# A change to a kernel

A Trainium2 kernel in Tile for eight cores. Each change is traced through the code before it is run; then its result is given, and at the end why.

## The inputs

From the reference program:

~~~python
D_MODEL = 1024
BATCH = 1
SEQ = 256
DEPTH = 1
D_MIX = D_MODEL
D_LRU = D_MIX // 2
N_LRU_BLOCKS = 8
LRU_BLOCK = D_LRU // N_LRU_BLOCKS
CONV_WIDTH = 4
RG_C = 8.0
N_HEADS = 8
HEAD_DIM = (D_MIX - D_LRU) // N_HEADS
D_ATTN = N_HEADS * HEAD_DIM
ROT_DIM = HEAD_DIM // 4
ROPE_THETA = 500000.0
MOBA_BLOCK = 256
MOBA_TOPK = 3
Q_CHUNK = 8
MEM_LEN = 256
N_XHEADS = 4
XHEAD_DIM = D_MODEL // N_XHEADS
N_GROUPS = 4
EXPERTS_PER_GROUP = 8
N_EXPERTS = N_GROUPS * EXPERTS_PER_GROUP
EXPERT_TOPK = 2
D_FF_EXPERT = D_MODEL // 2
MOE_ROWS = 128
D_IN = 2 * D_LRU + 3 * D_ATTN
EPS = 1e-6
kernel_name = 'hymba_rglru_moba_hmoe_block'
~~~

The reference program's inputs, by name, type and shape, before any split over the cores:

~~~text
x: bfloat16 [1, 256, 1024]
mem: bfloat16 [1, 256, 1024]
norm_mix: bfloat16 [1, 1024]
w_in: bfloat16 [1, 1024, 2560]
conv_w: bfloat16 [1, 4, 512]
conv_b: bfloat16 [1, 512]
w_rg: bfloat16 [1, 8, 64, 64]
b_rg: bfloat16 [1, 512]
w_ig: bfloat16 [1, 8, 64, 64]
b_ig: bfloat16 [1, 512]
lru_lambda: bfloat16 [1, 512]
norm_lru_out: bfloat16 [1, 512]
norm_attn_out: bfloat16 [1, 512]
w_out: bfloat16 [1, 1024, 1024]
norm_cross: bfloat16 [1, 1024]
norm_mem: bfloat16 [1, 1024]
w_xq: bfloat16 [1, 1024, 1024]
w_xkv: bfloat16 [1, 1024, 2048]
w_xo: bfloat16 [1, 1024, 1024]
norm_ffn: bfloat16 [1, 1024]
w_router_group: bfloat16 [1, 1024, 4]
b_router_group: bfloat16 [1, 4]
w_router_expert: bfloat16 [1, 1024, 32]
b_router_expert: bfloat16 [1, 32]
w_gate_up: bfloat16 [1, 32, 1024, 1024]
w_down: bfloat16 [1, 32, 512, 1024]
norm_final: bfloat16 [1024]
~~~

## The kernel

This version passes the check below.

~~~python
import numpy as np
import concourse.bass as bass
from concourse import mybir
from concourse.masks import make_identity
BF = mybir.dt.bfloat16
F16 = mybir.dt.float16
F32 = mybir.dt.float32
AF = mybir.ActivationFunctionType
OP = mybir.AluOpType
AX = mybir.AxisListType
EPS = 1e-6
ALL = ("core_a", "core_b", "hbm")
HEAD = ("core_a", "core_b")
CAP = 32
N0, N1, N2, N3 = 21, 6, 10, 5
def input_shard_spec():
    return {
        "conv_w": (None, None, ALL),
        "conv_b": (None, ALL),
        "w_rg": (None, ALL, None, None),
        "b_rg": (None, ALL),
        "w_ig": (None, ALL, None, None),
        "b_ig": (None, ALL),
        "lru_lambda": (None, ALL),
        "norm_lru_out": (None, ALL),
        "norm_attn_out": (None, ALL),
        "w_out": (None, None, HEAD),
        "norm_cross": (None, HEAD),
        "w_xq": (None, None, HEAD),
        "w_xo": (None, None, HEAD),
        "norm_ffn": (None, HEAD),
        "w_router_group": (None, HEAD, None),
        "w_router_expert": (None, HEAD, None),
        "w_gate_up": (None, ALL, None, None),
        "w_down": (None, ALL, None, None),
        "norm_final": (HEAD,),
    }
def _rope_tables():
    inv = 500000.0 ** (-np.arange(0, 16, 2, dtype=np.float32) / 16)
    ang = np.arange(256, dtype=np.float32)[:, None] * inv[None, :].astype(np.float32)
    c, s = np.cos(ang).T, np.sin(ang).T
    return np.concatenate([np.concatenate([c, c], 0), np.concatenate([-s, s], 0)], 1).astype(np.float32)
def kernel(tc, ins, outs):
    nc = tc.nc
    G8 = [list(range(8))]
    act, ts, tt, stt = nc.scalar.activation, nc.vector.tensor_scalar, nc.vector.tensor_tensor, nc.vector.scalar_tensor_tensor
    def dep(inst, on):
        tc.add_manual_dep(inst.ins, on.ins.name, mybir.DependencyInfo(mybir.DependencyClass.Sync, mybir.DependencyReason.DATA), reason="pace")
    def order(inst, on):
        tc.add_manual_dep(inst.ins, on.ins.name, mybir.DependencyInfo(mybir.DependencyClass.NoSync, mybir.DependencyReason.SCHED_ONLY), reason="order")
    ENG = {mybir.EngineType.PE, mybir.EngineType.Activation, mybir.EngineType.DVE, mybir.EngineType.SP}
    with tc.manual_schedule(engines=ENG), tc.tile_pool(name="sb", bufs=1) as sb, tc.tile_pool(name="psum", bufs=6, space=bass.MemoryType.PSUM) as pp, tc.tile_pool(name="psum2", bufs=2, space=bass.MemoryType.PSUM) as pp2:
        SHARE = {'P3': 't21', 'PA': 't21', 'kx': 't22', 'mask': 't22', 'R3': 't1', 'wk': 't1', 'wv': 't2', 'R5': 't2', 'xs': 't3', 'P6': 't3', 'xh': 't4', 'R6': 't4', 'P6b': 't8', 'R6b': 't1', 'xl': 't5', 'R2': 't5', 'mT': 't6', 'R7': 't6', 'mL': 't7', 'ot': 't7', 'W': 't8', 'P2': 't8', 'rope': 't9', 's1': 't9', 'rc': 't10', 'yb': 't10', 'junk2': 't10', 'junk3': 't9', 'dgx': 't20', 'dgm': 't20', 'Wsw': 't11', 'xsel': 't11', 'xp': 't12', 'hs': 't12', 'hb': 't13', 'r1': 't13', 'hT': 't14', 'r2': 't14', 'O': 't15', 'qT': 't15', 'kT': 't16', 'h2gT': 't16', 'wo': 't17', 'R4': 't17', 'ysq': 't18', 'h1gT': 't18'}
        def T(shape, dt, name):
            return sb.tile(shape, dt, name=name, tag=SHARE.get(name, name))
        def PS(dt=F32):
            return pp.tile([128, 512 if dt == F32 else 1024], dt, tag="ps", name="ps")
        def PK(dt=F32):
            return pp2.tile([128, 512 if dt == F32 else 1024], dt, tag="pk", name="pk")
        class InOrder:
            last = None
            def __getattr__(self, name):
                def call(*a, **k):
                    i = getattr(nc.gpsimd, name)(*a, **k)
                    if InOrder.last is not None:
                        order(i, InOrder.last)
                    InOrder.last = i
                    return i
                return call
        gp = InOrder()
        epst = T([128, 1], F32, "epst")
        nc.vector.memset(epst[:], EPS)
        xs = T([128, 2, 1024], BF, "xs")
        xv = ins["x"][0].rearrange("(h p) d -> p h d", p=128)
        nc.scalar.dma_start(out=xs[:, 0], in_=xv[:, 0])
        nc.scalar.dma_start(out=xs[:, 1], in_=xv[:, 1])
        gmr = T([128, 8], BF, "gmr")
        nc.scalar.dma_start(out=gmr[:], in_=ins["norm_mix"][0].rearrange("(p k) -> p k", p=128))
        prow = T([8, 128], BF, "prow")
        nc.vector.memset(prow[:], 0.0)
        wrib = T([64, 128], BF, "wrib")
        epst2 = T([128, 1], F32, "epst2")
        act(epst2[:], epst[:], AF.Square)
        nc.scalar.dma_start(out=wrib[:, 0:64], in_=ins["w_rg"][0, 0])
        nc.scalar.dma_start(out=wrib[:, 64:128], in_=ins["w_ig"][0, 0])
        pid = nc.sync.partition_id()
        onesb = T([128, 512], BF, "onesb")
        nc.vector.memset(onesb[:], 1.0)
        pls = pld = gp.dma_start
        ptt, pts = gp.tensor_tensor, gp.tensor_scalar
        lam = T([64, 1], BF, "lam")
        pls(out=lam[:], in_=ins["lru_lambda"][0].rearrange("(c o) -> c o", o=1))
        def ident(t):
            gp.memset(t[:], 0.0)
            gp.affine_select(out=t[:], in_=t[:], compare_op=OP.not_equal, fill=1.0, base=0, pattern=[[-1, 128]], channel_multiplier=1)
        idb = T([128, 128], BF, "idb")
        ident(idb)
        id32 = T([128, 128], F32, "id32")
        ident(id32)
        nhalf = T([128, 8], F32, "nhalf")
        gp.memset(nhalf[:], -0.5)
        W = T([128, 8, 320], BF, "W")
        i_w = []
        wj = ins["w_in"][0].rearrange("(p k) (j c) -> p (k j) c", p=128, j=5)
        for k in (0, 2, 4, 6):
            i_w.append(nc.sync.dma_start(out=W[:, k:k + 2].rearrange("p k (j c) -> p (k j) c", j=5), in_=wj[:, 5 * k:5 * k + 10, bass.ds(pid * 64, 64)]))
        pls(out=prow[6:7, 64:128], in_=ins["b_ig"][0:1, :])
        pls(out=prow[7:8, 0:64], in_=ins["norm_lru_out"][0:1, :])
        pls(out=prow[7:8, 64:128], in_=ins["norm_attn_out"][0:1, :])
        pls(out=prow[4:5, 0:64], in_=ins["conv_b"][0:1, :])
        pls(out=prow[6:7, 0:64], in_=ins["b_rg"][0:1, :])
        gmm = T([128, 8], BF, "gmm")
        rope = T([128, 512], F32, "rope")
        rt = nc.inline_tensor(_rope_tables(), name="ropetab")
        nc.vector.memset(rope[:, 0:256], 1.0)
        nc.vector.memset(rope[:, 256:512], 0.0)
        prow2 = T([4, 128], BF, "prow2")
        wr = T([128, 2, 36], BF, "wr")
        rb = T([128, 36], BF, "rb")
        gfrow = T([128, 256], BF, "gfrow")
        gzrow = T([128, 256], BF, "gzrow")
        ms = T([128, 2, 1024], BF, "ms")
        wk = T([128, 8, 256], BF, "wk")
        wv = T([128, 8, 256], BF, "wv")
        kvv = ins["w_xkv"][0].rearrange("(p k) c -> p k c", p=128)
        hd = (pid // 2) * 256
        wxo = T([128, 8, 256], BF, "wxo")
        wo = T([128, 2, 8, 256], BF, "wo")
        wov = ins["w_out"][0].rearrange("(h r p) c -> h p r c", h=2, p=64)
        wxq = T([128, 8, 256], BF, "wxq")
        wxqv = ins["w_xq"][0].rearrange("(k p) c -> p k c", p=128)
        wxov = ins["w_xo"][0].rearrange("(k p) c -> p k c", p=128)
        bulk = [(ms[:, h], ins["mem"][0, 128 * h:128 * h + 128, :]) for h in range(2)]
        bulk += [(wk[:, k:k + 4], kvv[:, k:k + 4, bass.ds(hd, 256)]) for k in (0, 4)]
        bulk += [(wv[:, k:k + 4], kvv[:, k:k + 4, bass.ds(hd + 1024, 256)]) for k in (0, 4)]
        bulk += [(wo[0:64, 0], wov[0]), (wo[64:128, 1], wov[1])]
        bulk += [(wxo[:, k:k + 4], wxov[:, k:k + 4]) for k in (0, 4)]
        bulk += [(wxq[:, k:k + 4], wxqv[:, k:k + 4]) for k in (0, 4)]
        wgu = [T([128, 8, 1024], BF, f"wgu{e}") for e in range(4)]
        wdn = [T([128, 4, 1024], BF, f"wdn{e}") for e in range(4)]
        for half in range(2):
            for e in range(4):
                v = ins["w_gate_up"][0, e].rearrange("(k p) f -> p k f", p=128)
                for k2 in range(0, 8, 2):
                    bulk.append((wgu[e][:, k2:k2 + 2, 512 * half:512 * half + 512], v[:, k2:k2 + 2, 512 * half:512 * half + 512]))
        for k in (0, 2):
            for n in range(2):
                for e in range(4):
                    v = ins["w_down"][0, e].rearrange("(k p) f -> p k f", p=128)
                    bulk.append((wdn[e][:, k:k + 2, 512 * n:512 * n + 512], v[:, k:k + 2, 512 * n:512 * n + 512]))
        prev = list(i_w)
        bulk = iter(bulk)
        def load(n, after=None):
            for j in range(n):
                x = next(bulk, None)
                if x is None:
                    return
                d = nc.sync.dma_start(out=x[0], in_=x[1])
                if after is not None and j == 0:
                    dep(d, after)
                dep(d, prev[-7] if len(prev) > 55 else prev[-4])
                prev.append(d)
        load(1)
        nc.sync.dma_start(out=prow[0:4, 0:64], in_=ins["conv_w"][0])
        load(1)
        nc.sync.dma_start(out=rope[0:16, :], in_=rt[:, :])
        nc.sync.dma_start(out=rope[64:80, :], in_=rt[:, :])
        load(1)
        nc.sync.dma_start(out=gmm[:], in_=ins["norm_mem"][0].rearrange("(p k) -> p k", p=128))
        load(N0 - 3)
        ones32 = T([128, 128], F32, "ones32")
        nc.vector.memset(ones32[:], 1.0)
        blk2 = T([128, 2], F32, "blk2")
        nc.vector.memset(blk2[:], 0.0)
        nc.vector.memset(blk2[0:64, 0:1], 1.0)
        nc.vector.memset(blk2[64:128, 1:2], 1.0)
        Wsw = T([128, 8, 128], BF, "Wsw")
        nc.vector.memset(Wsw[:], 0.0)
        xp = T([64, 259], F32, "xp")
        nc.vector.memset(xp[:, 0:3], 0.0)
        PA = T([128, 8, 64], F32, "PA")
        PL = T([128, 8, 66], F32, "PL")
        PAb, PLb = (t[:].rearrange("p s f -> p (s f)").bitcast(BF).rearrange("p (s f) -> p s f", s=8) for t in (PA, PL))
        cm = T([128, 3], F32, "cm")
        nc.vector.memset(cm[:], 1.0)
        nc.vector.memset(cm[:, 1:2], 0.0)
        mk = T([128, 2], F32, "mk")
        pidv = nc.vector.partition_id()
        nc.vector.tensor_copy(mk[:], cm[:, bass.ds(pidv % 2, 2)])
        def rsqrt(out, ss, n, cols, tmp):
            gp.tensor_scalar(tmp, ss, 1.0 / n, EPS, OP.mult, OP.add)
            gp.tensor_tensor(out, tmp, nhalf[:, 0:cols], OP.pow)
        def warm2(n):
            for _ in range(n):
                nc.tensor.matmul(p_s[:], onesb[:, 0:128], onesb[:], start=True, stop=True)
        def warm(n, src, ncol=512):
            w = PK()
            for _ in range(n):
                nc.tensor.matmul(w[:, 0:ncol], onesb[:, 0:128], src, start=True, stop=True)
        warm(5, onesb[:])
        gmix32 = T([128, 8], F32, "gmix32")
        nc.vector.tensor_copy(gmix32[:], gmr[:])
        junk = T([128, 1024], BF, "junk")
        junk2 = T([128, 1024], BF, "junk2")
        ssx = T([128, 4], F32, "ssx")
        rsx = T([128, 2], F32, "rsx")
        e1 = T([64, 12], F32, "e1")
        xh = T([128, 8, 256], BF, "xh")
        xl = T([128, 8, 256], BF, "xl")
        dgx = T([128, 2, 128], F32, "dgx")
        act(junk[:], xs[:, 0], AF.Square, accum_out=ssx[:, 0:1])
        stt(junk2[:], xs[:, 1], 1.0, xs[:, 1], OP.mult, OP.mult, accum_out=ssx[:, 1:2])
        rsqrt(rsx[:], ssx[:, 0:2], 1024, 2, ssx[:, 2:4])
        for h in range(2):
            pts(dgx[:, h], id32[:], rsx[:, h:h + 1], None, OP.mult)
        gp.memset(e1[:, 11:12], -1.0)
        def split2(pt, k2, g32, hi, lo):
            for k in (k2, k2 + 1):
                act(hi[:, k], pt[:, 256 * (k - k2):256 * (k - k2) + 256], AF.Copy, scale=g32[:, k:k + 1])
            for k in (k2, k2 + 1):
                stt(lo[:, k], pt[:, 256 * (k - k2):256 * (k - k2) + 256], g32[:, k:k + 1], hi[:, k], OP.mult, OP.subtract)
        def tpose2(src, k2, pt):
            for k in range(2):
                for h in range(2):
                    nc.tensor.transpose(pt[:, 256 * k + 128 * h:256 * k + 128 * h + 128], src[:, h].rearrange("p (d k) -> p k d", k=8)[:, k2 + k], idb[:])
            return pt
        xpt = [PS(BF) for _ in range(4)]
        for h in range(2):
            for k in range(8):
                nc.tensor.transpose(xpt[k // 2][:, 256 * (k % 2) + 128 * h:256 * (k % 2) + 128 * h + 128], xs[:, h].rearrange("p (d k) -> p k d", k=8)[:, k], idb[:])
        for k in range(0, 8, 2):
            split2(xpt[k // 2], k, gmix32, xh, xl)
            if k == 0:
                stt(e1[:, 8:9], lam[:], -1.0, lam[:], OP.mult, OP.min)
            if k == 4:
                act(e1[:, 1:2], e1[:, 8:9], AF.Exp)
        p_lru, p_qk, p_sw, p_v, p_g = PS(), PS(), PS(), PS(), PS()
        bcx, p_pr = PK(), PK(BF)
        xhl = (xh, xl)
        def proj(dst, wt, k, i, first, last):
            nc.tensor.matmul(dst[:, 0:256], wt, xhl[i][:, k], start=first, stop=last)
        def pj(dst, c, k, i):
            proj(dst, W[:, k, c:c + 128], k, i, k == 0 and i == 0, k == 7 and i == 1)
        for k in range(8):
            pj(p_lru, 0, k, 0)
            if k < 6:
                pj(p_qk, 128, k, 0)
            if k:
                pj(p_lru, 0, k - 1, 1)
                if k < 6:
                    pj(p_qk, 128, k - 1, 1)
        nc.tensor.matmul(bcx[:, 0:256], ones32[:], dgx[:].rearrange("p h t -> p (h t)"), start=True, stop=True)
        nc.tensor.transpose(p_pr[:, 0:8], prow[:], idb[0:8, 0:8])
        pj(p_lru, 0, 7, 1)
        for k, i in ((6, 0), (7, 0), (5, 1), (6, 1), (7, 1)):
            pj(p_qk, 128, k, i)
        for b in (0, 64):
            act(Wsw[:, :, b:b + 8], W[:, :, 128 + b + 8:128 + b + 16], AF.Copy)
            act(Wsw[:, :, b + 8:b + 16], W[:, :, 128 + b:128 + b + 8], AF.Copy)
        pts(e1[:, 2:3], e1[:, 1:2], 2.0, None, OP.add)
        ptt(e1[:, 2:3], e1[:, 2:3], e1[:, 11:12], OP.pow)
        ptt(e1[:, 2:3], e1[:, 2:3], e1[:, 1:2], OP.mult)
        ptt(e1[:, 3:4], e1[:, 2:3], e1[:, 2:3], OP.mult)
        pts(e1[:, 4:5], e1[:, 3:4], 2.0 / 3, 2.0, OP.mult, OP.add)
        ptt(e1[:, 4:5], e1[:, 4:5], e1[:, 2:3], OP.mult)
        wri = T([64, 128], F32, "wri")
        gp.tensor_copy(wri[:], wrib[:])
        xc = T([64, 256], F32, "xc")
        for k in range(8):
            for i in range(2):
                proj(p_sw, Wsw[:, k], k, i, k == 0 and i == 0, k == 7 and i == 1)
        rbc = T([128, 256], F32, "rbc")
        act(rbc[:], bcx[:, 0:256], AF.Copy)
        rc = T([128, 512], F32, "rc")
        r1 = T([128, 256], F32, "r1")
        r2 = T([128, 256], F32, "r2")
        ptt(rc[:, 0:256], rope[:, 0:256], rbc[:], OP.mult)
        ptt(rc[:, 256:512], rope[:, 256:512], rbc[:], OP.mult)
        sp4 = T([64, 2], F32, "sp4")
        qT = T([64, 256], F32, "qT")
        kT = T([64, 256], F32, "kT")
        pts(e1[:, 7:8], lam[:], -1.0, 0.0, OP.mult, OP.max)
        ssm = T([128, 4], F32, "ssm")
        rsm = T([128, 2], F32, "rsm")
        act(e1[:, 5:6], e1[:, 4:5], AF.Tanh, scale=0.5)
        for h in range(2):
            act(junk[:], ms[:, h], AF.Square, accum_out=ssm[:, h:h + 1])
        prm = T([128, 8], F32, "prm")
        nc.vector.tensor_copy(prm[:], p_pr[:, 0:8])
        cw32, cb32 = prm[0:64, 0:4], prm[0:64, 4:5]
        gy = prm[:, 7:8]
        bri = T([128, 1], F32, "bri")
        pts(bri[:], prm[:, 6:7], 0.5, None, OP.mult)
        pts(e1[:, 3:4], e1[:, 3:4], -0.5, 0.5, OP.mult, OP.add)
        ptt(e1[:, 3:4], e1[:, 3:4], e1[:, 11:12], OP.pow)
        ptt(e1[:, 6:7], e1[:, 2:3], e1[:, 5:6], OP.subtract)
        ptt(e1[:, 6:7], e1[:, 6:7], e1[:, 3:4], OP.mult)
        ptt(e1[:, 4:5], e1[:, 4:5], e1[:, 6:7], OP.add)
        ptt(e1[:, 4:5], e1[:, 4:5], e1[:, 7:8], OP.add)
        pts(sp4[:, 1:2], e1[:, 4:5], -4.0, None, OP.mult)
        pts(sp4[:, 0:1], e1[:, 4:5], 4.0, None, OP.mult)
        mask = T([128, 3, 128], F32, "mask")
        gp.memset(mask[:], 0.0)
        for j in (0, 2):
            gp.affine_select(out=mask[:, j], in_=mask[:, j], pattern=[[-1, 128]], compare_op=OP.is_ge, fill=-1e30, base=0, channel_multiplier=1)
        tt(xp[:, 3:259], p_lru[0:64, 0:256], rbc[0:64], OP.mult)
        def conv(j):
            stt(xc[:], xp[:, j:j + 256], cw32[:, j:j + 1], xc[:], OP.mult, OP.add)
        ts(xc[:], xp[:, 0:256], cw32[:, 0:1], cb32, OP.mult, OP.add)
        tt(r1[:], p_qk[:, 0:256], rc[:, 0:256], OP.mult)
        for j in range(1, 4):
            conv(j)
        nc.tensor.matmul(p_g[:, 0:256], wri[:], xc[:], start=True, stop=True)
        pk = (PK(), PK())
        for _ in range(2):
            nc.tensor.matmul(pk[0][:], onesb[:, 0:128], onesb[:], start=True, stop=True)
        g = T([64, 256], F32, "g")
        tt(r2[:], p_sw[:, 0:256], rc[:, 256:512], OP.mult)
        tt(qT[:], r1[0:64], r2[0:64], OP.add)
        tt(kT[:], r1[64:128], r2[64:128], OP.add)
        tt(g[:], p_lru[64:128, 0:256], rbc[64:128], OP.mult)
        g2 = T([64, 256], F32, "g2")
        tt(g2[:], g[:], g[:], OP.mult)
        ts(g2[:], g2[:], 0.044715, 1.0, OP.mult, OP.add)
        tt(g2[:], g2[:], g[:], OP.mult)
        gmem32 = T([128, 8], F32, "gmem32")
        gp.tensor_copy(gmem32[:], gmm[:])
        rsqrt(rsm[:], ssm[:, 0:2], 1024, 2, ssm[:, 2:4])
        dgm = T([128, 2, 128], F32, "dgm")
        for h in range(2):
            pts(dgm[:, h], id32[:], rsm[:, h:h + 1], None, OP.mult)
        pld(out=prow2[0:2, :], in_=ins["norm_cross"][0].rearrange("(c p) -> c p", c=2))
        pld(out=prow2[2:4, :], in_=ins["norm_ffn"][0].rearrange("(c p) -> c p", c=2))
        gp.tensor_copy(wo[64:128, 0], wo[0:64, 0])
        gp.tensor_copy(wo[0:64, 1], wo[64:128, 1])
        p_s = PS()
        nc.tensor.matmul(p_s[:, 0:128], qT[:, 0:128], kT[:, 0:128], start=True, stop=True)
        nc.tensor.matmul(p_s[:, 128:384], qT[:, 128:256], kT[:], start=True, stop=True)
        for h in range(2):
            for k in range(8):
                for i, a in enumerate((xh, xl)):
                    nc.tensor.matmul(p_v[:, 64 * h:64 * h + 64], a[:, k, 128 * h:128 * h + 128], W[:, k, 256:320], start=(k == 0 and i == 0), stop=(k == 7 and i == 1))
        mpt = [PS(BF) for _ in range(4)]
        tpose2(ms, 0, mpt[0])
        tpose2(ms, 2, mpt[1])
        tr = T([64, 256], F32, "tr")
        ti = T([64, 256], F32, "ti")
        act(tr[:], p_g[0:64, 0:256], AF.Tanh, bias=bri[0:64], scale=0.5)
        act(ti[:], p_g[64:128, 0:256], AF.Tanh, bias=bri[64:128], scale=0.5)
        av = T([64, 256], F32, "av")
        th_ = T([64, 256], F32, "th_")
        act(av[:], tr[:], AF.Exp, bias=sp4[:, 1:2], scale=sp4[:, 1:2])
        act(th_[:], tr[:], AF.Tanh, bias=sp4[:, 0:1], scale=sp4[:, 0:1])
        act(g2[:], g2[:], AF.Tanh, scale=0.7978845608028654)
        sm = T([128, 384], F32, "sm")
        mx = T([128, 6], F32, "mx")
        dg = T([128, 2, 128], F32, "dg")
        a2 = T([64, 256], F32, "a2")
        v32 = T([128, 2, 64], F32, "v32")
        blks = ((0, 128), (128, 384))
        stt(sm[:], p_s[:, 0:384], 0.125, mask[:].rearrange("p a b -> p (a b)"), OP.mult, OP.add)
        for i, (a, b) in enumerate(blks):
            nc.vector.reduce_max(mx[:, i:i + 1], sm[:, a:b], AX.X, negate=True)
            act(sm[:, a:b], sm[:, a:b], AF.Exp, bias=mx[:, i:i + 1], accum_out=mx[:, 2 + i:3 + i])
        tt(a2[:], av[:], av[:], OP.mult)
        stt(a2[:], a2[:], 1.0, th_[:], OP.add, OP.mult)
        act(a2[:], a2[:], AF.Sqrt)
        for i in range(2):
            nc.vector.reciprocal(mx[:, 4 + i:5 + i], mx[:, 2 + i:3 + i])
            ts(dg[:, i], id32[:], mx[:, 4 + i:5 + i], None, OP.mult)
        stt(ti[:], ti[:], 1.0, xc[:], OP.add, OP.mult)
        for h in range(2):
            ts(v32[:, h], p_v[:, 64 * h:64 * h + 64], rsx[:, h:h + 1], None, OP.mult)
        stt(g2[:], g2[:], 1.0, g[:], OP.add, OP.mult)
        p_t = PS()
        for i in range(3):
            nc.tensor.matmul(p_t[:, 128 * i:128 * i + 128], sm[:, 128 * i:128 * i + 128], dg[:, min(i, 1)], start=True, stop=True)
        pT = T([128, 3, 128], F32, "pT")
        tpose2(ms, 4, mpt[2])
        tpose2(ms, 6, mpt[3])
        hs = T([64, 256], F32, "hs")
        nc.vector.tensor_copy(pT[:].rearrange("p a b -> p (a b)"), p_t[:, 0:384])
        stt(ti[:], ti[:], 0.5, a2[:], OP.mult, OP.mult)
        nc.vector.tensor_tensor_scan(hs[:], av[:], ti[:], 0.0, OP.mult, OP.add)
        p_y = PS()
        pyv = p_y[64:128]
        nc.tensor.matmul(pyv[:, 0:128], v32[:, 0], pT[:, 0], start=True, stop=True)
        nc.tensor.matmul(pyv[:, 128:256], v32[:, 0], pT[:, 1], start=True, stop=False)
        nc.tensor.matmul(pyv[:, 128:256], v32[:, 1], pT[:, 2], start=False, stop=True)
        ysq = T([128, 256], F32, "ysq")
        RA = T([128, 8, 64], F32, "RA")
        RL = T([128, 8, 66], F32, "RL")
        hv = lambda ap: ap.rearrange("p (h t) -> p h t", h=2)
        RAL = [t[:].rearrange("p r f -> p (r f)").bitcast(BF).rearrange("p (r f) -> p r f", r=8) for t in (RL, RA)]
        p_n = p_y[:, 256:260]
        mT = T([128, 8, 256], BF, "mT")
        mL = T([128, 8, 256], BF, "mL")
        def mhi(k):
            act(mT[:, k], mpt[k // 2][:, 256 * (k % 2):256 * (k % 2) + 256], AF.Copy, scale=gmem32[:, k:k + 1])
        def mlo(k):
            stt(mL[:, k], mpt[k // 2][:, 256 * (k % 2):256 * (k % 2) + 256], gmem32[:, k:k + 1], mT[:, k], OP.mult, OP.subtract)
        for k in range(4):
            mhi(k)
        for k in range(2):
            mlo(k)
        bcm = p_t
        nc.tensor.matmul(bcm[:, 0:256], ones32[:], dgm[:].rearrange("p h t -> p (h t)"), start=True, stop=True)
        def kmm(i, k):
            for b in range(2):
                nc.tensor.matmul(pk[b][:, 0:256], wk[:, k, 128 * b:128 * b + 128], (mT, mL)[i][:, k], start=(k == 0 and i == 0), stop=(k == 7 and i == 1))
        for k in range(4):
            kmm(0, k)
        act(PAb[64:128, 0:2], hv(pyv[:, 0:256]), AF.Copy, scale=gy[64:128])
        for k in (4, 5):
            mhi(k)
            kmm(0, k)
        Y = T([64, 256], F32, "Y")
        stt(PAb[0:64, 0:2], hv(pyv[:, 0:256]), gy[64:128], PAb[64:128, 0:2], OP.mult, OP.subtract)
        nc.scalar.copy(PAb[:, 2:4], PAb[:, 0:2])
        for q in (4, 6):
            gp.tensor_copy(PAb[:, q:q + 2], PAb[:, 0:2])
        act(ysq[64:128], pyv[:, 0:256], AF.Square)
        stt(Y[:], hs[:], 0.5, g2[:], OP.mult, OP.mult)
        mbc = T([128, 256], F32, "mbc")
        act(mbc[:], bcm[:, 0:256], AF.Copy)
        ts(PLb[0:64, 0:2, 0:128], hv(Y[:]), gy[0:64], None, OP.mult)
        act(ysq[0:64], Y[:], AF.Square)
        for k in (6, 7):
            mhi(k)
        stt(PLb[64:128, 0:2, 0:128], hv(Y[:]), gy[0:64], PLb[0:64, 0:2, 0:128], OP.mult, OP.subtract)
        for q in (2, 4):
            nc.vector.tensor_copy(PLb[:, q:q + 2, 0:128], PLb[:, 0:2, 0:128])
        gp.tensor_copy(PLb[:, 6:8, 0:128], PLb[:, 0:2, 0:128])
        for j in range(2):
            nc.tensor.matmul(p_n[:, 2 * j:2 * j + 2], ysq[:, 128 * j:128 * j + 128], blk2[:], start=True, stop=True)
        i_P1 = act(PL[:, :, 64:66].rearrange("p (q h) c -> p q h c", h=2), p_n[:, 0:4].rearrange("p (h c) -> p h c", h=2).unsqueeze(1).to_broadcast([128, 4, 2, 2]), AF.Copy)
        def exchange(dst, src, **pat):
            with tc.collective(replica_groups=G8, shared_outs=[dst[:]], sems=1) as cc:
                (r,) = cc.sems
                inc = cc.remote_dma_broadcast_einops(dst[:], src[:], remote_sem=r, **pat)
                cc.wait_inc(r, inc, acquire=[dst[:]])
        with tc.collective(replica_groups=G8, shared_outs=[RA[:], RL[:]], sems=2) as cc:
            ra, rl = cc.sems
            ia = cc.remote_dma_broadcast_einops(RA[:], PA[:], remote_sem=ra, rearrange="R p S f -> S p R f")
            il = cc.remote_dma_broadcast_einops(RL[:], PL[:], remote_sem=rl, rearrange="R p S f -> S p R f")
            cc.wait_inc(ra, ia, acquire=[RA[:]])
            cc.wait_inc(rl, il, acquire=[RL[:]])
        load(N1, i_P1)
        nc.sync.dma_start(out=wr[:, :, 0:4], in_=ins["w_router_group"][0].rearrange("(c p) e -> p c e", p=128))
        nc.sync.dma_start(out=wr[:, :, 4:36], in_=ins["w_router_expert"][0].rearrange("(c p) e -> p c e", p=128))
        nc.sync.dma_start(out=rb[:, 0:4], in_=ins["b_router_group"][0].partition_broadcast(128))
        nc.sync.dma_start(out=rb[:, 4:36], in_=ins["b_router_expert"][0].partition_broadcast(128))
        nc.sync.dma_start(out=gfrow[:], in_=ins["norm_ffn"][0].partition_broadcast(128))
        kx = T([128, 2, 256], F32, "kx")
        vx = T([128, 2, 256], F16, "vx")
        prm2 = T([128, 4], F32, "prm2")
        nc.tensor.matmul(p_t[:, 256:260], prow2[:], idb[0:4, 0:4], start=True, stop=True)
        for k in (2, 3):
            mlo(k)
        nc.vector.tensor_copy(prm2[:], p_t[:, 256:260])
        gc, gf = [prm2[:, c:c + 1] for c in (0, 1)], [prm2[:, c:c + 1] for c in (2, 3)]
        mlo(4)
        xown = T([128, 256], BF, "xown")
        nc.vector.tensor_copy(xown[:], xs[:].rearrange("p h d -> p (h d)")[:, bass.ds(pidv % 2 * 1024 + pidv // 2 * 256, 256)])
        ssy = T([128, 8], F32, "ssy")
        rsy = T([128, 4], F32, "rsy")
        nc.vector.reduce_sum(ssy[:, 0:2], RL[:, :, 64:66].rearrange("p r q -> p q r"), AX.X)
        act(ssy[:, 2:4], ssy[:, 0:2], AF.Sqrt, bias=epst[:], scale=1.0 / 512)
        nc.vector.reciprocal(rsy[:, 0:2], ssy[:, 2:4])
        h1 = T([128, 2, 128], F32, "h1")
        ss1 = T([128, 1], F32, "ss1")
        P2t = T([128, 8 * 129], F32, "P2")
        P2 = P2t[:].bitcast(BF).rearrange("p (a b f) -> p a b f", a=4, b=2)
        P2f = P2t[:].rearrange("p (a b f) -> p a b f", a=4, b=2)
        h1gT = T([128, 256], F32, "h1gT")
        pLA = [PS(), PS()]
        for k in (6, 7):
            kmm(0, k)
        kmm(1, 0)
        for a in (1, 0):
            for R in range(8):
                nc.tensor.matmul(pLA[a][:, 0:256], RAL[a][:, R, 0:128], wo[:, a, R, :], start=(R == 0), stop=(R == 7))
        p_h = [PS(), PS()]
        h1f = h1[:].rearrange("p a b -> p (a b)")
        stt(h1f, pLA[1][:, 0:256], rsy[:, 1:2], xown[:], OP.mult, OP.add)
        for c in range(2):
            stt(h1[:, c], pLA[0][:, 128 * c:128 * c + 128], rsy[:, 0:1], h1[:, c], OP.mult, OP.add)
            nc.tensor.transpose(p_h[c][:, 0:128], h1[:, c], id32[:])
        stt(junk[:, 0:256], h1f, 1.0, h1f, OP.mult, OP.mult, accum_out=ss1[:])
        P2c = P2[:, :, :, 0:256].rearrange("p a j (c i t) -> p a j c i t", c=2, i=2)
        for c in range(2):
            act(P2c[:, 0, :, c, 0], hv(p_h[c][:, 0:128]), AF.Copy, scale=gc[c])
            stt(P2c[:, 0, :, c, 1], hv(p_h[c][:, 0:128]), gc[c], P2c[:, 0, :, c, 0], OP.mult, OP.subtract)
        for k in (1, 2, 3, 4):
            kmm(1, k)
        for hh in range(2):
            for j in range(2):
                i_P2 = pts(P2f[64 * hh:64 * hh + 64, :, j, 128:129], ss1[64 * j:64 * j + 64].unsqueeze(1).to_broadcast([64, 4, 1]), mk[64 * j:64 * j + 64, hh:hh + 1], None, OP.mult)
        for c in range(2):
            sl = slice(128 * c, 128 * c + 128)
            nc.vector.tensor_copy(P2[:, 1, :, sl], P2[:, 0, :, sl])
            nc.scalar.copy(P2[:, 2, :, sl], P2[:, 0, :, sl])
            nc.vector.tensor_copy(P2[:, 3, :, sl], P2[:, 0, :, sl])
        for c in range(2):
            act(h1gT[:, 128 * c:128 * c + 128], p_h[c][:, 0:128], AF.Copy, scale=gf[c])
        pv = (PS(), PS())
        def vmm(i):
            for b in range(2):
                for k in range(8):
                    nc.tensor.matmul(pv[b][:, 0:256], (mT, mL)[i][:, k, 128 * b:128 * b + 128], wv[:, k, :], start=(k == 0 and i == 0), stop=(k == 7 and i == 1))
        vmm(0)
        for k in (5, 6, 7):
            mlo(k)
            kmm(1, k)
        R2t = T([128, 8 * 129], F32, "R2")
        R2f = R2t[:].rearrange("p (r f) -> p r f", r=8)
        R2 = R2t[:].bitcast(BF).rearrange("p (r f) -> p r f", r=8)
        P2s = P2t[:].rearrange("p (a f) -> p a f", a=8)
        exchange(R2f, P2s, rearrange="R p S f -> S p R f")
        load(N2, i_P2)
        act(e1[:, 0:1], e1[:, 1:2], AF.Exp)
        for b in range(2):
            tt(kx[:, b], pk[b][:, 0:256], mbc[:], OP.mult)
        p_q = (PS(), PS())
        for b in range(2):
            for q in range(4):
                for c in range(2):
                    for i in range(2):
                        nc.tensor.matmul(p_q[b][:, 0:128], wxq[:, 2 * q + c, 128 * b:128 * b + 128], R2[:, 2 * q:2 * q + 2, 128 * c + 64 * i:128 * c + 64 * i + 64], start=(q == 0 and c == 0 and i == 0), stop=(q == 3 and c == 1 and i == 1))
        qx = T([128, 2, 128], F32, "qx")
        ssq = T([128, 6], F32, "ssq")
        nc.vector.reduce_sum(ssq[:, 0:1], R2f[:, :, 128:129].rearrange("p r f -> p f r"), AX.X)
        rsqrt(ssq[:, 2:3], ssq[:, 0:1], 1024, 1, ssq[:, 1:2])
        gp.tensor_scalar(ssq[:, 3:4], ssq[:, 2:3], 1.0 / 16, None, OP.mult)
        p_x = PS()
        for b in range(2):
            (act(qx[:, b], p_q[b][:, 0:128], AF.Copy) if b == 0 else nc.vector.tensor_copy(qx[:, b], p_q[b][:, 0:128]))
        for b in range(2):
            nc.tensor.matmul(p_x[:, 0:256], qx[:, b], kx[:, b], start=(b == 0), stop=(b == 1))
        vmm(1)
        mxx = T([128, 4], F32, "mxx")
        nc.vector.reduce_max(mxx[:, 0:1], p_x[:, 0:256], AX.X, negate=True)
        tt(mxx[:, 1:2], mxx[:, 0:1], ssq[:, 3:4], OP.mult)
        nc.vector.tensor_scalar(vx[:, 0], pv[0][:, 0:256], rsm[:, 0:1], None, OP.mult)
        px = T([128, 256], F16, "px")
        act(px[:], p_x[:, 0:256], AF.Exp, bias=mxx[:, 1:2], scale=ssq[:, 3:4], accum_out=mxx[:, 2:3])
        nc.vector.reciprocal(mxx[:, 3:4], mxx[:, 2:3])
        act(vx[:, 1], pv[1][:, 0:256], AF.Copy, scale=rsm[:, 1:2])
        dgq = T([128, 128], F16, "dgq")
        ts(dgq[:], id32[:], mxx[:, 3:4], None, OP.mult)
        p_p = PS()
        for b in range(2):
            nc.tensor.matmul(p_p[:, 128 * b:128 * b + 128], px[:, 128 * b:128 * b + 128], dgq[:], start=True, stop=True)
        pn = T([128, 256], F16, "pn")
        nc.vector.tensor_copy(pn[:], p_p[:, 0:256])
        p_o = PS()
        for d in range(2):
            for b in range(2):
                nc.tensor.matmul(p_o[:, 128 * d:128 * d + 128], vx[:, b, 128 * d:128 * d + 128], pn[:, 128 * b:128 * b + 128], start=(b == 0), stop=(b == 1))
        P3 = T([128, 8, 2, 64], F16, "P3")
        act(P3[:, 0:2], p_o[:, 0:256].rearrange("p (b h t) -> p h b t", b=2, h=2), AF.Copy)
        nc.vector.tensor_copy(P3[:, 2:4], P3[:, 0:2])
        nc.scalar.copy(P3[:, 4:6], P3[:, 0:2])
        i_P3 = nc.vector.tensor_copy(P3[:, 6:8], P3[:, 0:2])
        R3 = T([128, 8, 2, 64], F16, "R3")
        exchange(R3, P3, rearrange="R p S b t -> S p R b t")
        load(N3, i_P3)
        warm(6, onesb[:])
        triu = T([128, 128], BF, "triu")
        gp.affine_select(out=triu[:], in_=onesb[:, 0:128], pattern=[[1, 128]], compare_op=OP.is_gt, fill=0.0, base=0, channel_multiplier=-1)
        iot = T([128, CAP], F32, "iot")
        gp.iota(iot[:], pattern=[[1, CAP]], base=0, channel_multiplier=0, allow_small_or_imprecise_dtypes=True)
        wr32 = T([128, 2, 36], F32, "wr32")
        gp.tensor_copy(wr32[:], wr[:])
        p_2T, p_2N = (PS(), PS()), PS()
        for k in range(8):
            for j in range(2):
                nc.tensor.matmul(p_2N[64 * j:64 * j + 64, 0:256], R3[:, k - k % 2 + j, k % 2], wxo[:, k, :], start=(k == 0), stop=(k == 7), tile_position=(0, 64 * j))
        for c in range(2):
            for k in range(8):
                nc.tensor.matmul(p_2T[c][:, 0:128], wxo[:, k, 128 * c:128 * c + 128], R3[:, k - k % 2:k - k % 2 + 2, k % 2], start=(k == 0), stop=(k == 7))
        h2gT = T([128, 256], F32, "h2gT")
        h2 = T([128, 2, 128], F32, "h2")
        h2f = h2[:].rearrange("p a b -> p (a b)")
        P4 = T([128, 37], F32, "P4")
        tt(h2f, p_2N[:, 0:256], h1f, OP.add)
        act(junk[:, 0:256], h2f, AF.Square, accum_out=P4[:, 36:37])
        for c in range(2):
            stt(h2gT[:, 128 * c:128 * c + 128], p_2T[c][:, 0:128], gf[c], h1gT[:, 128 * c:128 * c + 128], OP.mult, OP.add)
        p_r = PS()
        for c in range(2):
            nc.tensor.matmul(p_r[:, 0:36], h2gT[:, 128 * c:128 * c + 128], wr32[:, c], start=(c == 0), stop=(c == 1))
        warm(22, onesb[:])
        i_P4 = act(P4[:, 0:36], p_r[:, 0:36], AF.Copy)
        R4 = T([128, 8, 37], F32, "R4")
        P5 = T([128, 256], BF, "P5")
        tt(P5[:], h2f, gfrow[:], OP.mult)
        R5 = T([128, 8, 256], BF, "R5")
        load(100, i_P4)
        nc.sync.dma_start(out=gzrow[:], in_=ins["norm_final"][:].partition_broadcast(128))
        lg = T([128, 2, 37], F32, "lg")
        rs2 = T([128, 2, 2], F32, "rs2")
        R4v = R4[:].rearrange("p (q h) e -> p h e q", h=2)
        with tc.collective(replica_groups=G8, shared_outs=[R4[:], R5[:]], sems=2) as cc:
            r4, r5 = cc.sems
            i4 = cc.remote_dma_broadcast_einops(R4[:], P4[:], remote_sem=r4, repeat="R p f -> S p R f")
            i5 = cc.remote_dma_broadcast_einops(R5[:], P5[:], remote_sem=r5, repeat="R p f -> S p R f")
            cc.wait_inc(r4, i4, acquire=[R4[:]])
            nc.vector.reduce_sum(lg[:, :, 36:37], R4v[:, :, 36:37], AX.X)
            gp.tensor_scalar(rs2[:, :, 0:1], lg[:, :, 36:37], 1.0 / 1024, EPS, OP.mult, OP.add)
            gp.tensor_tensor(rs2[:, :, 1:2], rs2[:, :, 0:1], nhalf[:, 0:2].unsqueeze(2), OP.pow)
            order(cc.wait_inc(r5, i5, acquire=[R5[:]]), InOrder.last)
        for h in range(2):
            nc.vector.reduce_sum(lg[:, h, 0:36], R4v[:, h, 0:36], AX.X)
        L = T([128, 2, 36], F32, "L")
        for h in range(2):
            stt(L[:, h], lg[:, h, 0:36], rs2[:, h, 1:2], rb[:], OP.mult, OP.add)
        gl, el = L[:, :, 0:4], L[:, :, 4:36].rearrange("p h (g e) -> p h g e", g=4)
        bc = lambda ap, n: ap.to_broadcast([128, 2, n])
        rt_ = T([128, 2, 16], F32, "rt_")
        gd = T([128, 2, 4], F32, "gd")
        ge = T([128, 2, 4], F32, "ge")
        m1 = T([128, 2, 4], F32, "m1")
        ed = T([128, 2, 4, 8], F32, "ed")
        e2 = T([128, 2, 4, 8], F32, "e2")
        m2 = T([128, 2, 4], F32, "m2")
        w2 = T([128, 2, 4], F32, "w2")
        sel = T([128, 2, 4, 8], F32, "sel")
        nc.vector.reduce_max(m1[:], el, AX.X)
        nc.vector.reduce_max(rt_[:, :, 0], gl, AX.X)
        tt(ed[:], el, m1[:].unsqueeze(3).to_broadcast([128, 2, 4, 8]), OP.subtract)
        tt(gd[:], gl, bc(rt_[:, :, 0:1], 4), OP.subtract)
        ts(e2[:], ed[:], 0.0, -1e30, OP.is_ge, OP.mult)
        act(ge[:], gd[:], AF.Exp)
        ts(gd[:], gd[:], 0.0, None, OP.is_ge)
        tt(e2[:], e2[:], ed[:], OP.add)
        nc.vector.reduce_max(m2[:], e2[:], AX.X)
        tt(sel[:], ed[:], m2[:].unsqueeze(3).to_broadcast([128, 2, 4, 8]), OP.is_ge)
        Go = T([128, 2, 4], F32, "Go")
        Mb = T([128, 2, 4], BF, "Mb")
        Ma = T([128, 2, 32], BF, "Ma")
        pos = T([128, 2, 4], F32, "pos")
        cnt = T([128, 2], F32, "cnt")
        cnti = T([128, 1], mybir.dt.int32, "cnti")
        own = lambda t: t[:].rearrange("p h g e -> p h (g e)")[:, :, bass.ds(pidv * 4, 4)]
        tt(sel[:], sel[:], gd[:].unsqueeze(3).to_broadcast([128, 2, 4, 8]), OP.mult)
        act(w2[:], m2[:], AF.Exp)
        act(ed[:], ed[:], AF.Exp)
        nc.vector.tensor_copy(Mb[:], own(sel))
        p_c = PS()
        nc.tensor.matmul(p_c[:, 0:4], triu[:], Mb[:, 0], start=True, stop=True)
        nc.tensor.matmul(p_c[:, 4:8], triu[:], Mb[:, 1], start=True, stop=False)
        nc.tensor.matmul(p_c[:, 4:8], onesb[:, 0:128], Mb[:, 0], start=False, stop=True)
        ts(pos[:], own(sel), -1000.0, 1000.0, OP.mult, OP.add)
        nc.vector.tensor_copy(Ma[:], sel[:].rearrange("p h g e -> p h (g e)"))
        nc.vector.reduce_sum(rt_[:, :, 1], ge[:], AX.X)
        tt(pos[:], pos[:], p_c[:, 0:8].rearrange("p (h e) -> p h e", h=2), OP.add)
        for h in range(2):
            nc.tensor.matmul(p_c[:, 8:40], onesb[:, 0:128], Ma[:, h], start=(h == 0), stop=(h == 1))
        def gates():
            ts(w2[:], w2[:], 1.0, None, OP.add)
            tt(w2[:], w2[:], bc(rt_[:, :, 1:2], 4), OP.mult)
            nc.vector.reciprocal(w2[:], w2[:])
            tt(ed[:], ed[:], w2[:].unsqueeze(3).to_broadcast([128, 2, 4, 8]), OP.mult)
            nc.vector.reduce_max(cnt[:, 0:1], p_c[:, 8:40], AX.X)
            nc.vector.tensor_copy(Go[:], own(ed))
            nc.vector.tensor_copy(cnti[:], cnt[:, 0:1])
        P6 = T([128, 2, 8, 128], BF, "P6")
        P6b = T([128, 2, 8, 128], BF, "P6b")
        R6b = T([128, 2, 8, 128], BF, "R6b")
        O = T([128, 8, CAP], F32, "O")
        Og = T([128, 8, CAP], BF, "Og")
        Ow = T([128, 2, 128], BF, "Ow")
        GT = T([128, 256], BF, "GT")
        xsel = T([128, 8, 128], BF, "xsel")
        s1 = T([128, 512], F32, "s1")
        hb = T([128, 512], BF, "hb")
        hT = T([128, 4, 128], BF, "hT")
        yb = T([128, 1024], BF, "yb")
        pgu = [None, None]
        def gather():
            pxs = [PS() for _ in range(4)]
            for R in range(8):
                for h in range(2):
                    nc.tensor.matmul(pxs[R // 2][:, 128 * (R % 2):128 * (R % 2) + 128], R5[:, R - R % 2 + h, 128 * (R % 2):128 * (R % 2) + 128], Ow[:, h], start=(h == 0), stop=(h == 1))
            for i in range(4):
                (nc.vector.tensor_copy if i % 2 else nc.scalar.copy)(xsel[:, 2 * i:2 * i + 2].rearrange("p a b -> p (a b)"), pxs[i][:, 0:256])
        def gate_up():
            pgu[:] = PS(), PS()
            for n in range(2):
                for k in range(8):
                    for e in range(4):
                        nc.tensor.matmul(pgu[n][32 * e:32 * e + 32, :], xsel[:, k, 32 * e:32 * e + 32], wgu[e][:, k, 512 * n:512 * n + 512], start=(k == 0), stop=(k == 7), tile_position=(0, 32 * e))
        def experts(first):
            tt(O[:], iot[:].unsqueeze(1).to_broadcast([128, 8, CAP]), pos[:].rearrange("p h e -> p (h e)").unsqueeze(2).to_broadcast([128, 8, CAP]), OP.is_equal)
            for h in range(2):
                ts(Ow[:, h], O[:, 4 * h:4 * h + 4].rearrange("p e s -> p (e s)"), rs2[:, h, 1:2], None, OP.mult)
            gather()
            if first:
                gates()
            stt(Og[:], O[:], 0.5, Go[:].rearrange("p h e -> p (h e)").unsqueeze(2).to_broadcast([128, 8, CAP]), OP.mult, OP.mult)
            gate_up()
            if first:
                warm(2, onesb[:])
            pt = PS(BF)
            for h in range(2):
                nc.tensor.transpose(pt[:, 128 * h:128 * h + 128], Og[:, 4 * h:4 * h + 4].rearrange("p e s -> p (e s)"), idb[:])
            nc.scalar.copy(GT[:], pt[:, 0:256])
            pg, pu = pgu
            for n in (0, 256):
                act(s1[:, n:n + 256], pg[:, n:n + 256], AF.Tanh, scale=0.5)
                stt(s1[:, n:n + 256], s1[:, n:n + 256], 1.0, pg[:, n:n + 256], OP.add, OP.mult)
            if first:
                warm(6, onesb[:])
            ph = (PS(BF), PS(BF))
            for n in (0, 1):
                tt(hb[:, 256 * n:256 * n + 256], s1[:, 256 * n:256 * n + 256], pu[:, 256 * n:256 * n + 256], OP.mult)
                for k in range(2):
                    nc.tensor.transpose(ph[n][:, 128 * k:128 * k + 128], hb[:, 256 * n + 128 * k:256 * n + 128 * k + 128], idb[:])
                nc.scalar.copy(hT[:, 2 * n:2 * n + 2].rearrange("p a b -> p (a b)"), ph[n][:, 0:256])
            eng = (nc.vector.tensor_copy, nc.scalar.copy)
            if not first:
                for n in range(2):
                    pd = PS()
                    for k in range(4):
                        for e in range(4):
                            nc.tensor.matmul(pd[32 * e:32 * e + 32, :], hT[:, k, 32 * e:32 * e + 32], wdn[e][:, k, 512 * n:512 * n + 512], start=(k == 0), stop=(k == 3), tile_position=(0, 32 * e))
                    eng[n](yb[:, 512 * n:512 * n + 512], pd[:])
                for h in range(2):
                    for n in range(2):
                        pd = PS()
                        nc.tensor.matmul(pd[:], GT[:, 128 * h:128 * h + 128], yb[:, 512 * n:512 * n + 512], start=True, stop=True)
                        for q in range(2):
                            eng[n](P6b[:, :, 4 * n + 2 * q + h], pd[:, 256 * q:256 * q + 256].rearrange("p (c f) -> p c f", c=2))
                return
            pq = [PK(), PK()]
            def down(kk, n):
                for k in (kk, kk + 1):
                    for e in range(4):
                        nc.tensor.matmul(pq[n][32 * e:32 * e + 32, :], hT[:, k, 32 * e:32 * e + 32], wdn[e][:, k, 512 * n:512 * n + 512], start=(k == 0), stop=(k == 3), tile_position=(0, 32 * e))
            def back(q):
                for h in range(2):
                    pd = PS()
                    nc.tensor.matmul(pd[:, 0:256], GT[:, 128 * h:128 * h + 128], yb[:, 256 * q:256 * q + 256], start=True, stop=True)
                    eng[(h + q) % 2](P6[:, :, 2 * q + h], pd[:, 0:256].rearrange("p (c f) -> p c f", c=2))
            for n in range(2):
                down(0, n)
            for n in range(2):
                down(2, n)
                for q in (2 * n, 2 * n + 1):
                    eng[1 - q % 2](yb[:, 256 * q:256 * q + 256], pq[n][:, 256 * (q % 2):256 * (q % 2) + 256])
            for q in range(4):
                back(q)
        experts(True)
        warm(5, onesb[:])
        p_f = (PK(), PK())
        for h in range(2):
            nc.tensor.matmul(p_f[h][:, 0:128], id32[:], h2[:, h], start=True, stop=False)
        nmax = nc.values_load(cnti[0:1, 0:1], min_val=0, max_val=256)
        with tc.If(nmax > CAP):
            with tc.For_i(CAP, nmax, CAP):
                nc.vector.tensor_scalar(pos[:], pos[:], -float(CAP), None, OP.add)
                experts(False)
                for h in range(2):
                    exchange(R6b[:, h], P6b[:, h], rearrange="R p S f -> S p R f")
                for h in range(2):
                    nc.vector.reduce_sum(s1[:, 128 * h:128 * h + 128], R6b[:, h].rearrange("p r f -> p f r"), AX.X)
                    nc.tensor.matmul(p_f[h][:, 0:128], id32[:], s1[:, 128 * h:128 * h + 128], start=False, stop=False)
        R6 = T([128, 2, 8, 128], BF, "R6")
        with tc.collective(replica_groups=G8, shared_outs=[R6[:]], sems=2) as cc:
            incs = [cc.remote_dma_broadcast_einops(R6[:, h], P6[:, h], remote_sem=cc.sems[h], rearrange="R p S f -> S p R f") for h in range(2)]
            for h in range(2):
                cc.wait_inc(cc.sems[h], incs[h], acquire=[R6[:, h]])
        act(junk[:, 0:1], epst[:], AF.Sqrt)
        P7 = T([128, 2, 128], BF, "P7")
        P8 = T([128, 2], F32, "P8")
        R7 = T([128, 2, 8, 128], BF, "R7")
        R8 = T([128, 8, 2], F32, "R8")
        for h in range(2):
            for r in range(8):
                nc.tensor.matmul(p_f[h][:, 0:128], idb[:], R6[:, h, r], start=False, stop=(r == 7))
            act(junk[:, 0:128], p_f[h][:, 0:128], AF.Square, accum_out=P8[:, h:h + 1])
            tt(P7[:, h], p_f[h][:, 0:128], gzrow[:, 128 * h:128 * h + 128], OP.mult)
        ss7 = T([128, 6], F32, "ss7")
        ot = T([128, 2, 8, 128], BF, "ot")
        o5 = ot[:].rearrange("p h (q c) f -> p h c q f", c=2)
        r5_ = R7[:].rearrange("p c (q h) f -> p h c q f", h=2)
        ov = outs[0][0].rearrange("(h p) d -> p h d", p=128)
        with tc.collective(replica_groups=G8, shared_outs=[R7[:], R8[:]], sems=3) as cc:
            rep_ = "R p f -> S p R f"
            i0 = cc.remote_dma_broadcast_einops(R7[:, 0], P7[:, 0], remote_sem=cc.sems[0], repeat=rep_)
            i8 = cc.remote_dma_broadcast_einops(R8[:], P8[:], remote_sem=cc.sems[2], repeat=rep_)
            i1 = cc.remote_dma_broadcast_einops(R7[:, 1], P7[:, 1], remote_sem=cc.sems[1], repeat=rep_)
            cc.wait_inc(cc.sems[0], i0, acquire=[R7[:, 0]])
            cc.wait_inc(cc.sems[2], i8, acquire=[R8[:]])
            cc.wait_inc(cc.sems[1], i1, acquire=[R7[:, 1]])
        nc.vector.reduce_sum(ss7[:, 0:2], R8[:].rearrange("p (q h) c -> p h q c", h=2), AX.XY)
        act(ss7[:, 2:4], ss7[:, 0:2], AF.Sqrt, bias=epst[:], scale=1.0 / 1024)
        nc.vector.reciprocal(ss7[:, 4:6], ss7[:, 2:4])
        sc = lambda h: ss7[:, 4 + h:5 + h]
        ts(o5[:, 0, 0], r5_[:, 0, 0], sc(0), None, OP.mult)
        act(o5[:, 1, 0], r5_[:, 1, 0], AF.Copy, scale=sc(1))
        ts(o5[:, 0, 1], r5_[:, 0, 1], sc(0), None, OP.mult)
        nc.sync.dma_start(out=ov[:, 0], in_=ot[:, 0].rearrange("p a b -> p (a b)"))
        ts(o5[:, 1, 1, 0:3], r5_[:, 1, 1, 0:3], sc(1), None, OP.mult)
        act(o5[:, 1, 1, 3:4], r5_[:, 1, 1, 3:4], AF.Copy, scale=sc(1))
        nc.sync.dma_start(out=ov[:, 1], in_=ot[:, 1].rearrange("p a b -> p (a b)"))
~~~

## The check

Each version is built for the chip and then run in the instruction-level simulator with its race detector on. The run must end, and the outputs must be finite and agree with the reference within bounds. A version can fail by a data race, a semaphore race, a deadlock, NaN or inf, wrong values, a read of memory that it has not written, or a refusal by the build. The simulator fills memory that was never written with NaN and refuses most reads of bytes that still belong to an earlier tile. Tile gives a tile its slot at its first write; tiles of one tag take their slots in the order in which the code first writes them, while other ready work may be reordered; a deadlock over slots is found when the kernel is built.

## Change 1, to the kernel above

~~~diff
--- before.py
+++ after.py
@@ -571,7 +571,7 @@
         iot = T([128, CAP], F32, "iot")
         gp.iota(iot[:], pattern=[[1, CAP]], base=0, channel_multiplier=0, allow_small_or_imprecise_dtypes=True)
         wr32 = T([128, 2, 36], F32, "wr32")
-        gp.tensor_copy(wr32[:], wr[:])
+        gp.tensor_scalar(wr32[:], wr[:], 32.0, None, OP.mult)
         p_2T, p_2N = (PS(), PS()), PS()
         for k in range(8):
             for j in range(2):
@@ -607,8 +607,7 @@
             i5 = cc.remote_dma_broadcast_einops(R5[:], P5[:], remote_sem=r5, repeat="R p f -> S p R f")
             cc.wait_inc(r4, i4, acquire=[R4[:]])
             nc.vector.reduce_sum(lg[:, :, 36:37], R4v[:, :, 36:37], AX.X)
-            gp.tensor_scalar(rs2[:, :, 0:1], lg[:, :, 36:37], 1.0 / 1024, EPS, OP.mult, OP.add)
-            gp.tensor_tensor(rs2[:, :, 1:2], rs2[:, :, 0:1], nhalf[:, 0:2].unsqueeze(2), OP.pow)
+            gp.tensor_scalar(rs2[:, :, 1:2], lg[:, :, 36:37], 1024 * EPS, -0.5, OP.add, OP.pow)
             order(cc.wait_inc(r5, i5, acquire=[R5[:]]), InOrder.last)
         for h in range(2):
             nc.vector.reduce_sum(lg[:, h, 0:36], R4v[:, h, 0:36], AX.X)
@@ -688,36 +687,32 @@
         def gate_up():
             pgu[:] = PS(), PS()
             for n in range(2):
+                if n:
+                    act(s1[:], pgu[0][:], AF.Tanh, scale=0.5)
+                    stt(s1[:], s1[:], 1.0, pgu[0][:], OP.add, OP.mult)
                 for k in range(8):
                     for e in range(4):
                         nc.tensor.matmul(pgu[n][32 * e:32 * e + 32, :], xsel[:, k, 32 * e:32 * e + 32], wgu[e][:, k, 512 * n:512 * n + 512], start=(k == 0), stop=(k == 7), tile_position=(0, 32 * e))
         def experts(first):
             tt(O[:], iot[:].unsqueeze(1).to_broadcast([128, 8, CAP]), pos[:].rearrange("p h e -> p (h e)").unsqueeze(2).to_broadcast([128, 8, CAP]), OP.is_equal)
             for h in range(2):
-                ts(Ow[:, h], O[:, 4 * h:4 * h + 4].rearrange("p e s -> p (e s)"), rs2[:, h, 1:2], None, OP.mult)
+                ts(Ow[:, h], O[:, 4 * h:4 * h + 4].rearrange("p e s -> p (e s)"), rs2[:, h, 1:2], 32.0, OP.mult, OP.mult)
             gather()
             if first:
                 gates()
             stt(Og[:], O[:], 0.5, Go[:].rearrange("p h e -> p (h e)").unsqueeze(2).to_broadcast([128, 8, CAP]), OP.mult, OP.mult)
             gate_up()
-            if first:
-                warm(2, onesb[:])
-            pt = PS(BF)
-            for h in range(2):
-                nc.tensor.transpose(pt[:, 128 * h:128 * h + 128], Og[:, 4 * h:4 * h + 4].rearrange("p e s -> p (e s)"), idb[:])
-            nc.scalar.copy(GT[:], pt[:, 0:256])
-            pg, pu = pgu
-            for n in (0, 256):
-                act(s1[:, n:n + 256], pg[:, n:n + 256], AF.Tanh, scale=0.5)
-                stt(s1[:, n:n + 256], s1[:, n:n + 256], 1.0, pg[:, n:n + 256], OP.add, OP.mult)
-            if first:
-                warm(6, onesb[:])
+            pu = pgu[1]
             ph = (PS(BF), PS(BF))
             for n in (0, 1):
                 tt(hb[:, 256 * n:256 * n + 256], s1[:, 256 * n:256 * n + 256], pu[:, 256 * n:256 * n + 256], OP.mult)
                 for k in range(2):
                     nc.tensor.transpose(ph[n][:, 128 * k:128 * k + 128], hb[:, 256 * n + 128 * k:256 * n + 128 * k + 128], idb[:])
                 nc.scalar.copy(hT[:, 2 * n:2 * n + 2].rearrange("p a b -> p (a b)"), ph[n][:, 0:256])
+            pt = PS(BF)
+            for h in range(2):
+                nc.tensor.transpose(pt[:, 128 * h:128 * h + 128], Og[:, 4 * h:4 * h + 4].rearrange("p e s -> p (e s)"), idb[:])
+            nc.scalar.copy(GT[:], pt[:, 0:256])
             eng = (nc.vector.tensor_copy, nc.scalar.copy)
             if not first:
                 for n in range(2):
@@ -749,7 +744,10 @@
                 down(2, n)
                 for q in (2 * n, 2 * n + 1):
                     eng[1 - q % 2](yb[:, 256 * q:256 * q + 256], pq[n][:, 256 * (q % 2):256 * (q % 2) + 256])
-            for q in range(4):
+                if n == 0:
+                    for q in range(2):
+                        back(q)
+            for q in (2, 3):
                 back(q)
         experts(True)
         warm(5, onesb[:])
~~~

### Trace

1. The diff, in order.
 - `wr32`: a Pool copy becomes `gp.tensor_scalar(wr32[:], wr[:], 32.0, None, OP.mult)`, [128,2,36], bf16 in, fp32 out.
 - `rs2`: two Pool instructions become one, `(lg + 1024*EPS)` to the power -0.5, into `rs2[:, :, 1:2]`; `rs2[:, :, 0:1]` loses its writer.
 - `gate_up`: the Tanh and the `stt` on `pgu[0]` move between the n=0 and n=1 matmuls, at 512 columns instead of 2 x 256; `s1` (tag t9).
 - `Ow`: a second scalar, 32.0.
 - `experts`: two `warm` calls go; `pt` and `GT` move behind `ph` and `hT`; tag "ps", 6 banks.
 - `back(0)` and `back(1)` move into the `n == 0` trip of the down loop.

2. Is the scale of the logits kept? Old `rs2` was r = (S/1024 + EPS)^-0.5. The new value is (S + 1024*EPS)^-0.5 = r/32, since sqrt(1024) = 32. S is column 36 of `R4`, from `accum_out=P4[:, 36:37]`, which does not pass through `wr32`. Columns 0 to 35 come from `p_r = h2gT @ wr32`, now 32 times larger. In `stt(L[:, h], lg[:, h, 0:36], rs2[:, h, 1:2], rb[:], OP.mult, OP.add)` the product is 32 * r/32, and `rb` is added unscaled. The factor 32 is a power of two, so its own multiplication is exact in normal fp32; only the rsqrt rounds differently, by a tiny amount.

3. Who else reads `rs2`? `Ow` reads `rs2[:, h, 1:2]` and multiplies by 32.0, giving O * r as before, for both `experts(True)` and the loop's trips. `P5` does not use `wr32`. Nothing printed reads `rs2[:, :, 0:1]` any more, so the unwritten column meets no reader. `nhalf` still serves `rsqrt`.

4. Are the new operands legal? The Pool `tensor_scalar` takes SBUF only, with [128,2,1] on both sides. `OP.pow` already runs on this engine as `tensor_tensor`; here it is the second op of a `tensor_scalar` with an immediate. The Trainium skill does not say which Pool forms accept pow, and no printed line shows this pair. The risk stays open but no line makes it a fault. For `Ow`, one pointer scalar and one immediate are mixed; the skill's page on scalar operands lets an immediate be fp32 whatever the other scalar is, and the pointer here is fp32 too.

5. Does the shorter Pool chain lose an order? The `reduce_sum` on DVE writes `lg[:, :, 36:37]`, the Pool instruction reads it, and DVE later reads `rs2` in `stt(L...)`; these are tile accesses, for which semaphores are generated. `InOrder.last` is now the single `tensor_scalar`, so `order(cc.wait_inc(r5, ...), InOrder.last)` still puts the r5 wait behind it. The removed instruction's dependency on its own predecessor vanishes with it.

6. Does `s1` read an unfinished `pgu[0]`, or collide with the n=1 matmuls? For n=0, k runs 0 to 7 and e 0 to 3, writing partitions 32e to 32e+31, all 128, over 512 columns: 2 KiB, one bank. The Tanh depends on those writes. At n=1 the matmuls write `pgu[1]`, a separate tile. The PSUM page names same bank and quadrant as the collision; two live tiles hold different banks, so ACT or DVE on one and PE on the other do not meet. The Tanh and then `stt` each read `pgu[0]`, but `stt` needs the Tanh's `s1`, which separates the two readers. `stt` takes only `pgu[0]` from PSUM, its other tensor input being SBUF.

7. Is `s1` there in time? `gate_up` is called after its `T([128, 512], F32, "s1")`. Tag t9 is 2048 bytes for both `rope` and `s1`; `rope` was last read in building `rc`. Every column 0 to 511 is written before `hb` reads 256n to 256n+255. In the overflow loop, `s1[:, 128*h:...]` is also rewritten by the R6b sum and read by the identity matmul; the barrier at the loop's back edge puts the next trip's Tanh after that read.

8. Can the six "ps" banks lock? Before `gather`, `p_c` may be live. The gather writes `pxs` 0 to 3, making 5; `pgu[0]` makes 6. `pgu[1]` then needs a release. `pxs[0]` is released by a `scalar.copy` that stands before the Tanh on ACT, and `p_c` by `gates()`, whose DVE instruction stands before the new `stt`. Neither waits on `pgu[1]`. Next come `ph[0]`, `ph[1]` and `pt`: with both `pgu` live that is 5, and the `pgu[0]` bank is free after `stt`. In-order PE reaches `ph[0]` after n=1; DVE's `tt(hb...)` needs only `s1` and `pgu[1]`. No cycle appears.

9. Is `GT` still ahead of its reader? `Og` is written on DVE before `gate_up`. PE order is the `ph` transposes, the `pt` transposes, then down. ACT copies `hT` for n=0 and 1, then `GT`. `back` reads `GT` afterwards in the first branch; the `not first` branch, whose own matmul reads `GT`, also follows the moved lines. An even count of bf16 columns from each aligned 128-column start fills whole words, so the transpose pairing rule of the PSUM page is met.

10. Run the down loop. PE: down(0,0), down(0,1), down(2,0), back(0), back(1), down(2,1), back(2), back(3). At n=0, k=2,3 close `pq[0]` with stop at k=3; q=0 and 1 copy columns 0:256 and 256:512 into `yb[:, 0:512]`, all that back(0) and back(1) read. At n=1, q=2,3 fill 512:1024. The group open in `pq[1]` during back(0) survives: `start=True` there clears bits only in the `pd` bank, and `pq[1]` is another bank. `P6` slots 2q+h for q 0 to 3 cover 0 to 7 once each.

11. Do the back banks stall? Each `pd` is released by a DVE or ACT copy placed right after it in code, ahead of the n=1 `yb` copies. back(0) and back(1) take four banks; by then `pgu`, `ph` and `pt` have readers already issued, none waiting on down(2,1). For "pk" the removed `warm` calls only drop two tiles; `pq`, the later `warm(5)` and `p_f` take two slots in turn after the `yb` copies.

12. Weighing. Values, banks, slots and first writes close. The riskiest new access is the early read of `pgu[0]` beside the matmuls into `pgu[1]`; `pgu[:] = PS(), PS()` gives them separate banks. The residue is the Pool `tensor_scalar` with pow, which nothing printed refuses. The forecast is a pass.

Verdict before the run: it passes the check (chance of passing: 80 in 100).

### Result

The version was refused by the build.

~~~text
AssertionError: tensor_scalar on nc.gpsimd: op0=add and op1=pow must each be one of bypass, add, subtract, mult, max, min, is_equal, is_gt, is_ge, is_le, is_lt, the Pool engine's TENSOR_SCALAR op set (neuron-cc: NCC_IXCG966 "Instruction engine check failed (Pool)"; a bit-vector op pair is a Vector-engine-only form there, NCC_IBIR766). not_equal and the bit-vector ops run on nc.vector.tensor_scalar; divide, pow, mod and abs_max on neither engine's tensor_scalar
~~~

## Trying a fix

The message refuses a `tensor_scalar` on `nc.gpsimd` whose op0 is add and op1 is pow. The only such line is `gp.tensor_scalar(rs2[:, :, 1:2], lg[:, :, 36:37], 1024 * EPS, -0.5, OP.add, OP.pow)`, which the change set in place of a mult/add and a separate `tensor_tensor` pow. Step 4 saw the open risk but let it pass. By the message, pow runs on neither engine's `tensor_scalar`, so moving the line to `nc.vector` would not help; add alone is in the Pool set. The repair can supply the sum S + 1024*EPS by `tensor_scalar` and the power by `tensor_tensor` with `nhalf`, the form already used in `rsqrt`. The factor 32 stays folded in `wr32` and `Ow`. The other Pool `tensor_scalar` lines use only mult, add and max, so none shares the slip.

~~~diff
--- before.py
+++ after.py
@@ -608,5 +608,6 @@
             cc.wait_inc(r4, i4, acquire=[R4[:]])
             nc.vector.reduce_sum(lg[:, :, 36:37], R4v[:, :, 36:37], AX.X)
-            gp.tensor_scalar(rs2[:, :, 1:2], lg[:, :, 36:37], 1024 * EPS, -0.5, OP.add, OP.pow)
+            gp.tensor_scalar(rs2[:, :, 0:1], lg[:, :, 36:37], 1024 * EPS, None, OP.add)
+            gp.tensor_tensor(rs2[:, :, 1:2], rs2[:, :, 0:1], nhalf[:, 0:2].unsqueeze(2), OP.pow)
             order(cc.wait_inc(r5, i5, acquire=[R5[:]]), InOrder.last)
         for h in range(2):
~~~

Both Pool forms are now ones the build accepts. The pair gives (S + 1024*EPS)^-0.5 = r/32, which cancels the 32 in `wr32` and in `Ow`. `rs2[:, :, 0:1]` has its writer again, and `InOrder.last` is the pow, so the r5 wait stays behind it. No tile or bank is added. The build stopped early, so the moved `pgu[0]` reads and the earlier `back` calls are still untested; their order and six banks appear to close. Chance of passing: 88 in 100.

The patched version passed the check.

The run confirms that the build accepts the split and that the outputs agree; the patched version was not run on a chip. The patch cures the fault. It gives up only the fusion of the two Pool instructions, and keeps the factor 32 and the moved lines, which the run covered together but did not test alone. The addition could also stand on `nc.vector` after its `reduce_sum`, untried.

## Why change 1 failed

The deciding rule comes from the message: each op of a Pool `tensor_scalar` must be in the printed set of eleven; the message makes no exception for shape or memory. Before the change, `rs2` took its power from a Pool `tensor_tensor` against `nhalf`, which holds -0.5 in all 8 columns, so pow never stood in a `tensor_scalar`.

On a chip. The build refuses this version, so no program exists and nothing reaches a chip.

The trace in hindsight. Step 4 went wrong. It reached the exact operand, "here it is the second op of a `tensor_scalar` with an immediate", noted that "no printed line shows this pair", and still wrote that "no line makes it a fault". Step 12 repeated "which nothing printed refuses". The assumption was that pow, accepted in a Pool `tensor_tensor`, carries over to `tensor_scalar`.

The kernel before the change gave a hint, not proof. Every pow in it, in `rsqrt`, in the `e1` lines and in `rs2`, is a Pool `tensor_tensor`. `nhalf` exists to hold -0.5 as a tensor, and `e1[:, 11:12]` is set to -1.0 for the same use, though an immediate would have been shorter. The list of allowed ops itself comes from the message.

Step 2's arithmetic for the factor 32 holds, and the patched version keeps that scale. In step 11, "ahead of the n=1 `yb` copies" holds only for the `pd` copies of `back(0)` and `back(1)`; those of `back(2)` and `back(3)` stand after them, which is harmless.

To carry over. When a change fuses Pool instructions into one `tensor_scalar`, check each op against that instruction's own op set: pow in a Pool `tensor_tensor` does not license pow there, and constants kept as tensors such as `nhalf` are a sign of it.
